# A change to a kernel

A Trainium2 kernel in raw Bass. Each change is traced through the code before it is run; then its result is given, and at the end why.

## The inputs

From the reference program:

~~~python
D_MODEL = 1024
BATCH = 1
SEQ = 256
DEPTH = 2
GRID_W = 64
CTX_LEN = 256
HEAD_DIM = 64
A_HEADS = 8
A_KV_HEADS = 2
B_HEADS = 8
NB_KH_MAX = 8
NB_KW = 16
C_HEADS = 16
C_KV_HEADS = 2
C_WINDOW = 128
Q_BLOCK = 128
D_FF = 2816
CONV_W = 3
ROPE_THETA = 10000.0
LN_EPS = 1e-5
RMS_EPS = 1e-6
NEG = -1e30
DN_ALPHA = (2 * DEPTH) ** 0.25
DN_BETA = (8 * DEPTH) ** -0.25
N_EVEN = (DEPTH + 1) // 2
N_ODD = DEPTH // 2
A_Q = A_HEADS * HEAD_DIM
A_KV = A_KV_HEADS * HEAD_DIM
B_W = B_HEADS * HEAD_DIM
EVEN_IN = A_Q + 2 * A_KV + 3 * B_W
EVEN_MIX = A_Q + B_W
C_Q = C_HEADS * HEAD_DIM
C_KV = C_KV_HEADS * HEAD_DIM
ODD_IN = C_Q + 2 * C_KV
ODD_MIX = C_Q
EPS = 1e-6
CONV_CH = 512
CONV_WIDTH = 31
N_HEADS = 8
V_DIM = 2 * HEAD_DIM
QK_W = N_HEADS * 2 * HEAD_DIM
ATTN_W = N_HEADS * V_DIM
ROPE_BASE = 10000.0
POOL_CH = 512
POOL_WINDOWS = (2, 4, 8, 16)
POOL_GROUP = POOL_CH // len(POOL_WINDOWS)
N_BRANCH = 3
D_FF_2 = -(-(8 * D_MODEL) // (3 * 256)) * 256
N_MOD = 6
COL_A = 0
def setup_inputs(seed=0):
    out = dict(first_inputs(seed))
    for name, value in second_inputs(seed + 1).items():
        if name != "x":
            out[name + "_2"] = value
    return out
def setup_inputs(seed=0):
    import zlib
    import numpy as np
    out = dict(_drawn_inputs(seed))
    spreads = {}
    factors = {'ctx': 4.601,
     'ada_b': 5.574,
     'ev_q_gain': 8.0,
     'ev_k_gain': 8.0,
     'ev_rpb': 8.0,
     'od_sink': 8.0,
     'ffn_conv_b': 8.0,
     'g_pre_mix_2': 6.291,
     'g_post_mix_2': 6.661,
     'b_gate_2': 8.0,
     'conv_b_2': 8.0,
     'conv_ln_g_2': 8.0,
     'conv_ln_b_2': 8.0,
     'lam_q1_2': 8.0,
     'lam_k1_2': 8.0,
     'lam_q2_2': 3.695,
     'lam_k2_2': 4.314,
     'subln_g_2': 8.0,
     'g_pre_ffn_2': 5.025,
     'g_post_ffn_2': 7.005}
    for name, (base, spread) in spreads.items():
        noise = np.random.default_rng([zlib.crc32(name.encode()), seed]).standard_normal(out[name].shape)
        drawn = base * np.exp(spread * noise) if base else spread * noise
        out[name] = __import__('jax').numpy.asarray(drawn.astype(out[name].dtype))
    for name, factor in factors.items():
        out[name] = (out[name] * factor).astype(out[name].dtype)
    return out
~~~

## The kernel

This version passes the check below. Parts that the changes do not touch are left out, as marked.

~~~python
from contextlib import ExitStack
import math
import numpy as np
import concourse.bass as bass
from concourse import mybir
F32 = mybir.dt.float32
F32R = mybir.dt.float32r
ALU = mybir.AluOpType
ACT = mybir.ActivationFunctionType
AX_X = mybir.AxisListType.X
P = 128
D = 1024
KC = D // P
S = 256
TOK = 2 * S
TT = TOK // P
HD = 64
# ... lines 18 to 36 left out
    at, out = 0, {}
# ... lines 38 to 41 left out
V1, NV1 = columns([("mod_b", 48), ("ln_g", 16), ("ln_b", 16), ("conv_w", 3 * 2 * FC), ("conv_b", 2 * FC),
                   ("q_gain", 1), ("k_gain", 1), ("sink", 16)])
# ... lines 44 to 54 left out
    def __init__(self, name, groups, tiles, n, emptied, kind="features", halved=True, source=None, first=0, skip=0):
        self.name, self.groups, self.tiles, self.n, self.kind, self.halved = name, groups, tiles, n, kind, halved
        self.emptied = emptied if isinstance(emptied, tuple) else (emptied, emptied)
        self.per = len(tiles)
        self.source, self.first, self.skip = source or name, first, skip
        self.bank = 4 if name.startswith("merge") else 0
        self.packed = name in ("down1_1", "up2_1", "down2_1")
        self.step = 8 if name.startswith("branch") else RING if self.per == 1 else 2
# ... lines 63 to 68 left out
    def modulation(b, l, *parts):
        plan.extend(Linear(f"mod{b}_{l}_{i}", 4, [8] * 4, 2, "vector", "rows", False) for i in parts)
# ... lines 71 to 114 left out
    slab, emptied, last, half = 0, {"scalar": 0, "vector": 0}, {i: None for i in (0, 1, 4, 5)}, 0
    for i, L in enumerate(plan):
        L.next = plan[i + 1] if i + 1 < len(plan) else None
        L.slab0, L.half0 = slab, half
        L.empty0 = dict(emptied)
        L.before = [last[L.bank], last[L.bank + 1]]
# ... lines 121 to 131 left out
    uses, last = [0] * (SPARE + WIDE), [0] * (SPARE + WIDE)
    for first, slots, start, parts, places in ((0, SPARE, 8, ("1_1_0",), [("mix1_0", g, 3) for g in (4, 5, 6)] + [("mix1_0", 7, 2), ("up1_0", 3, 5)]),
                          (0, SPARE, 8, ("2_1_0", "2_1_1"), [("merge_0", g, 1) for g in (5, 6, 7)] +
                           [("out_0", g, 2) for g in (4, 5, 6, 7)] + [("up2_0", 3, 21)]),
                          (SPARE, WIDE, 0, ("2_1_2",), [("branch_1", 3, WIDE), ("up2_1", 3, 2)])):
        slabs = iter([(part, k) for part in parts for k in range(16)])
        slot = first + start
        for name, g, count in places:
# ... lines 140 to 147 left out
def build(nc, T):
# ... lines 149 to 151 left out
    with ctx:
        def sem(name):
            return ctx.enter_context(nc.semaphore(name))
        bank = [ctx.enter_context(nc.psum_tensor(f"bank{i}", [P, 512], F32)) for i in range(8)]
# ... lines 156 to 160 left out
        def view(name, at, words, dt=F32):
# ... lines 162 to 169 left out
        QK_ = view("qk", R_2, 16 * TOK)
        VT_ = view("v_tokens", R_2 + 4 * 16 * TOK, TT * D)
        HF = view("h_space", R_H, KC * TOK)
        LF = view("l_space", R_L, KC * TOK)
        SC_ = view("conv_space", R_C, 8 * TOK)
        TMP_ = sb("tmp", 2 * TOK)
        RS_ = sb("rstd", TOK)
# ... lines 177 to 185 left out
        nsink = sb("minus_sink", 16)
        NS = 32
        smax = sb("smax", NS)
        ssum = sb("ssum", NS)
        srec = sb("srec", NS)
        ssink = sb("ssink", NS)
# ... lines 192 to 195 left out
        CL_ = view("conv_low", R_C, 8 * TOK, F32R)
# ... lines 197 to 199 left out
        X, QK, G, SC = chunks(X_, KC), chunks(QK_, 16), chunks(BIG, 24), chunks(SC_, 8)
        HH, HL, FH, FL, OH = chunks(HH_, KC), chunks(HL_, KC), chunks(FH_, FC), chunks(FL_, FC), chunks(OHL, 16)
        HS, O, CL = chunks(HF, KC), chunks(LF, KC), chunks(CL_, 8)
        CV, PM = SC[:, 0:4, :], SC[:, 4:8, :]
        TMP = chunks(TMP_, 2)
# ... lines 205 to 210 left out
        VT = VT_[:, :].rearrange("p (t d) -> p t d", t=TT)
        MOD = mod[:, :].rearrange("p (k j s) -> p k j s", k=4, s=2)
        MDS = mods[:, :].rearrange("p (l k c s) -> p l k c s", l=2, k=4, s=2)
# ... lines 214 to 216 left out
        PW = S + 2 * POOL_PAD
        PADS = BIG[:, 0:12 * PW]
        PP = PADS[:, 0:8 * PW].rearrange("p (c s n) -> p c s n", c=4, s=2)
# ... lines 220 to 222 left out
        BIAS = BIG[:, 13 * TOK:13 * TOK + 8 * 2 * S].rearrange("p (h q t) -> p h q t", h=8, q=2)
        MASKB = BIG[:, 22 * TOK:22 * TOK + 2 * S].rearrange("p (q t) -> p q t", q=2)
        MASKC = BIG[:, 23 * TOK:23 * TOK + 2 * S].rearrange("p (q t) -> p q t", q=2)
        COS, SIN = con[:, C_COS:C_COS + S], con[:, C_SIN:C_SIN + S]
        ONES, IDENT = con[:, C_ONE:C_ONE + P], con[:, C_ID:C_ID + P]
        def SELECT(q):
# ... lines 229 to 236 stand in the diff
        def vcol(layer, at, n=1):
            return vec[:, bass.ds(at + NV * (layer % 2), n)]
# ... lines 239 to 270 left out
        sc_done, nm_ready, ex_ready, pr_ready = sem("scores_done"), sem("max_ready"), sem("exp_ready"), sem("probs_ready")
        tr_done, pt_ready, pv_done, o_ready = sem("probs_turned"), sem("turned_copied"), sem("pv_done"), sem("o_ready")
# ... lines 273 to 288 left out
            def __init__(self, eng, s):
                self.eng, self.s, self.n = eng, s, 0
            def inc(self, ins):
                ins.then_inc(self.s, 1)
                self.n += 1
                return self.n
            def wait(self, n):
                self.eng.wait_ge(self.s, n)
            def link(self, ins):
                self.wait(self.inc(ins))
# ... lines 299 to 302 left out
            def __init__(self, L, g, u, turn):
                self.L, self.g, self.u, self.turn = L, g, u, turn
# ... lines 305 to 358 left out
        def begin(L, ahead, slabs=range(AHEAD_SLABS)):
            for k in slabs:
# ... lines 361 to 427 stand in the diff
            assert 3 * share["glu"] + 4 * share["p"] + 8 * share["q"] + 16 * share["kv"] + (last + 1) * share["gate"] >= 4 * (CONV_TAPS - 1)
        block = ctx.enter_context(nc.Block())
        @block.sync
        def _(sp):
            sp.dma_start(cvec[:, :], T["cvecs"]).then_inc(cvec_in, 16)
            for k in range(16):
                sp.dma_start(FIRST[:, k * SLAB * P:(k + 1) * SLAB * P],
                             T["w_mod1_0_0"][k // 4, k % 4]).then_inc(first_landed[k], 16)
            sp.dma_start(X[:, 0:2, :], T["x"][:, 0:2, :]).then_inc(x_in[0], 16)
            for L in ORDER:
                w = T["w_" + L.source]
                def load(at):
                    for j in range(L.per):
# ... lines 441 to 453 left out
                        for one in SPARE_LOADS.get((L.name, at.g), ()) if isinstance(at.g, int) else ():
                            _, slot, _, freed = SPARE_ORDER[one]
# ... lines 456 to 468 left out
        def _(pe):
# ... lines 470 to 548 left out
            def mod_slab(name, k):
                L = LIN["mod" + name]
                g, j = divmod(k, L.per)
                at = At(L, g, g % L.step, None)
                pe.wait_ge(*at.landed(j))
                slab = raw[:, at.slot(j):at.slot(j) + SLAB * P].rearrange("p (q n) -> p q n", q=4)
                mod_products(name, k, slab).then_inc(slab_done, 1)
# ... lines 556 to 628 left out
            def values_by_token(name, spaces, beside=None):
                L = LIN[name]
                at, tiles = L.empty0["scalar"], L.n // P
                def extra(g):
                    if g:
                        value_turn(spaces[(g - 1) % 2], at + g, tiles)
                    if beside is not None:
                        beside(g)
# ... lines 637 to 693 stand in the diff
            def coming():
# ... lines 695 to 704 left out
            def stored():
# ... lines 706 to 817 left out
            for l in range(2):
# ... lines 819 to 826 left out
                for i in range(3):
                    linear(f"gate_{l}_{i}", of_h(w), extra=lambda g: conv_norm(8 * i + g, l, w))
                n["pool"] += 4
                linear(f"group_{l}", lambda kc, at: PM[:, at.g, 0:w], [(pool_ready, n["pool"])])
                g4 = LIN[f"group_{l}"]
# ... lines 832 to 838 stand in the diff
                    if g == 0:
                        pe.wait_ge(h_ready, halves)
                        pe.wait_ge(rows_copied, n["rows"] + len(beside))
# ... lines 842 to 845 left out
                    if h > 1:
                        pe.wait_ge(h_ready, halves + h - 1)
# ... lines 848 to 903 left out
        def _(act):
# ... lines 905 to 952 left out
            def mod_copy(name):
                b, space, _ = MODS[name]
                if name == "1_0_0":
                    act.wait_ge(first_rows, 1)
                elif (name, 15) in SPARE_ORDER:
                    act.wait_ge(spare_done, SPARE_ORDER[name, 15][0])
                else:
                    act.wait_ge(slab_done, At(LIN["mod" + name], 3, 1, None).full())
                nc.scalar.copy(space[:, 0:256], bank[b][:, 0:256]).then_inc(rows_copied, 1)
# ... lines 962 to 998 left out
            def high_out(c):
                w = TOK if n["layer"] == 0 else S
                nc.scalar.copy(OH[:, c, 0:w], O[:, c, 0:w]).then_inc(hh_ready, 1)
# ... lines 1002 to 1120 left out
            def first_norm():
# ... lines 1122 to 1127 left out
                def high_normed(c):
# ... lines 1129 to 1133 left out
                    nc.scalar.copy(HH[:, c, :], O[:, c, :]).then_inc(hh_ready, 1)
                for c in range(KC):
                    n["norm"] += 1
                    act.wait_ge(norm_ready, n["norm"])
                    for s in range(1 + c % 2):
                        cols = slice(s * S, s * S + S)
                        ins = nc.scalar.activation(O[:, c, cols], X[:, c, cols], ACT.Identity,
                                                   scale=MDS[:, 0, 2, c, s:s + 1], bias=MDS[:, 0, 3, c, s:s + 1])
                    ins.then_inc(half_ready, 1)
                    if c == 0:
                        high_normed(0)
# ... lines 1145 to 1201 stand in the diff
            nc.scalar.activation(pairs, cvec[:, :].rearrange("p (k s) -> p k s", k=16), ACT.Silu).then_inc(silu_c, 1)
            act.wait_ge(vec_in, 32)
            act.wait_ge(small_ready, 3)
            for l in range(2):
                act.wait_ge(lam_ready, l + 1)
                nc.scalar.activation(small[:, 6 + 2 * l:8 + 2 * l], small[:, 2 + 2 * l:4 + 2 * l], ACT.Exp).then_inc(lam_exp, 1)
            mod_copy("1_0_0")
            for l in range(2):
                w, ns = (TOK, 2) if l == 0 else (S, 1)
                n["layer"] = l
                if l == 0:
                    modulate(0, 0, 0, 0, 2, False, LIN["ev_qk"])
                    def head_norm(g):
# ... lines 1215 to 1219 left out
                        if 0 <= j < 5:
# ... lines 1221 to 1223 left out
                            nc.scalar.activation(RS_[:, :], bank[6 + j % 2][:, :], ACT.Sqrt, scale=1.0 / HD,
                                                 bias=small[:, 1:2]).then_inc(hroot_ready, 1)
# ... lines 1226 to 1228 left out
                else:
                    copies("od_q", lambda at: G[:, at.g + 1, 0:S], lambda g: True, after=seam_od_after, between=seam_od)
                    copies("od_k", lambda at: G[:, at.g, :])
# ... lines 1232 to 1248 stand in the diff
                def ctx_modulated(g):
                    if 1 <= g < 5:
# ... lines 1251 to 1346 left out
            for l in range(2):
# ... lines 1348 to 1361 left out
                def gate(first, i):
                    def one(at):
                        act.wait_ge(slab_done, at.full())
                        nc.scalar.activation(G[:, at.g + first, 0:w], bank[at.u % 2][:, 0:w], ACT.Sigmoid,
                                             bias=vcol(l, at.g + (V2["b_gate"] + first))).then_inc(emptied["scalar"], 1)
# ... lines 1367 to 1379 left out
                def square_out(h):
                    for t in range(w // P):
                        cols = slice(t * P, t * P + P)
                        nc.scalar.activation(QK[:, h, cols], O[:, h, cols], ACT.Square,
                                             accum_out=ssink[:, 4 * h + t:4 * h + t + 1]).then_inc(sub_sq, 1)
# ... lines 1385 to 1389 left out
                def high_branch(first):
                    for c in range(first, first + 4):
                        nc.scalar.copy(HH[:, c, 0:w], SC[:, c, 0:w]).then_inc(hh_ready, 1)
                attend(f"diff_{l}", square_out)
                act.wait_ge(silu_c, 1 + 4 * (l + 1))
                high_branch(0)
# ... lines 1396 to 1405 stand in the diff
                act.wait_ge(sub_inverse, l + 1)
# ... lines 1407 to 1473 left out
        def _(dve):
# ... lines 1475 to 1680 left out
            def rope(chunk):
# ... lines 1682 to 1685 left out
                own.link(v.tensor_tensor(chunk, chunk, COS, ALU.mult))
                v.tensor_tensor(chunk, chunk, t, ALU.add).then_inc(rope_done, 1)
            def low_out(c):
# ... lines 1689 to 1760 stand in the diff
            quarters = IDENT.rearrange("p (i h g s) -> p i g h s", i=2, h=2, s=2)
# ... lines 1762 to 1766 left out
            v.tensor_scalar(nsink[:, :], vcol(1, V1["sink"], 16), -1.0, None, ALU.mult).then_inc(small_ready, 1)
            v.tensor_scalar(small[:, 13:14], vcol(0, V1["q_gain"]), SCALE, None, ALU.mult).then_inc(small_ready, 1)
# ... lines 1769 to 1779 left out
            for l in range(2):
                w, ns = (TOK, 2) if l == 0 else (S, 1)
                n["layer"] = l
                if l == 0:
# ... lines 1784 to 1798 left out
                    def bias_masked(at):
                        for h in range(2 * at.g, min(2 * at.g + 2, 8)):
                            v.tensor_tensor(BIAS[:, h, :, :], BIAS[:, h, :, :], MASKB, ALU.add).then_inc(bias_ready, 1)
# ... lines 1802 to 1805 left out
                else:
# ... lines 1807 to 1809 left out
                    products("od_q", between=seam_od)
                    n["x"] += KC
                    products("od_k", lambda at: turn_chunks((1, 2)))
# ... lines 1813 to 1819 stand in the diff
                        n["root"] += 1
                        n["stat"] += 1
                        dve.wait_ge(root_ready, n["root"])
                        v.reciprocal(RS_[:, S:TOK], RS_[:, S:TOK]).then_inc(ctx_inverse, 1)
# ... lines 1824 to 2334 left out
        for i, first in enumerate(GATES):
# ... lines 2336 to 2365 left out
        count = np.clip(t + w // 2, 0, S) - np.clip(t - w // 2, 0, S)
# ... lines 2367 to 2371 left out
    first = np.clip(col - 8, 0, GRID_W - 16)
    near = (col[None, :] >= first[:, None]) & (col[None, :] < first[:, None] + 16)
    window = np.abs(t[None, :] - t[:, None]) <= 128
# ... lines 2375 to 2387 left out
~~~

## The check

Each version is built for the chip and then run in the instruction-level simulator with its race detector on. The run must end, and the outputs must be finite and agree with the reference within bounds. A version can fail by a data race, a semaphore race, a deadlock, NaN or inf, wrong values, a read of memory that it has not written, or a refusal by the build. The simulator fills memory that was never written with NaN and refuses most reads of bytes that still belong to an earlier tile.

## Change 1, to the kernel above

~~~diff
--- before.py
+++ after.py
@@ -229,8 +229,9 @@
             return IDENT[:, 32 * q:32 * q + 1].to_broadcast([P, P])
         ROT, HEADS = con[:, C_ROT:C_ROT + P], con[:, C_HEAD:C_HEAD + P]
         PROB = [HS[:, i, :] for i in range(6)]
-        PROBT = [HS[:, 6 + i, :] for i in range(2)]
-        PAIR_PROBT = PROBT + [SC[:, 2 + i, :] for i in range(2)]
+        DIFF_PROBT = [HS[:, 6 + i, :] for i in range(2)] + [RS_[:, :], TMP[:, 1, :]]
+        HEAD_PROB = PROB + [SC[:, i, :] for i in range(2)]
+        HEAD_PROBT = [HS[:, 6 + i, :] for i in range(2)] + [SC[:, 2 + i, :] for i in range(4)] + [TMP[:, i, :] for i in range(2)]
         PAIR_SCORES = [bank[i] for i in (2, 3, 4, 1)]
         DIFF_SCORES = [bank[i] for i in (2, 3, 4, 0)]
         OUTB = bank[7]
@@ -361,67 +362,90 @@
                 ahead((At(L, k // L.per, k // L.per, None), k % L.per))
         def streams(ap, ns):
             return ap.rearrange("p (s n) -> p s n", s=ns)
-        def units_pair(qchunk, kchunk, chunk0, vcols, tiles, mask, sink, shared):
+        def pairs_of_heads(qchunk, kchunk, chunk0, vcols, tiles, mask, sink, shared):
             out = []
             for c in range(8 if sink else 4):
                 for qt in tiles:
                     keys = slice(0, TOK) if qt < 2 else slice(S, TOK)
-                    k0 = keys.start // P
+                    count, k0 = (keys.stop - keys.start) // P, keys.start // P
                     v0 = vcols + (0 if shared else c * P)
                     halves = [slice(HD * i, HD * i + HD) for i in range(2)]
                     out.append(dict(
-                        subs=[(G[rows, qchunk + c, qt * P:(qt + 1) * P], G[rows, kchunk + (0 if shared else c), keys])
-                              for rows in halves],
-                        T=keys.stop - keys.start, diff=False, sink=c if sink else None,
-                        masks=None if qt >= 2 or mask is None else [mask(2 * c + i, qt) for i in range(2)],
-                        v=[[VT[:, k0 + t, v0 + HD * i:v0 + HD * i + HD] for t in range((keys.stop - keys.start) // P)]
-                           for i in range(2)],
-                        rows=halves, out=O[:, chunk0 + c, qt * P:(qt + 1) * P]))
+                        subs=[[(G[rows, qchunk + c, t * P:(t + 1) * P], G[rows, kchunk + (0 if shared else c), keys])
+                               for rows in halves] for t in (qt, qt + 1)],
+                        T=count * P, sink=c if sink else None,
+                        masks=None if qt >= 2 or mask is None else [[mask(2 * c + i, t) for i in range(2)] for t in (qt, qt + 1)],
+                        v=[[VT[:, k0 + t, v0 + HD * i:v0 + HD * i + HD] for t in range(count)] for i in range(2)],
+                        rows=halves, out=O[:, chunk0 + c, qt * P:(qt + 2) * P]))
             return out
-        def units_diff(tiles):
+        def pairs_of_maps(tiles):
             out = []
             for h in range(8):
                 for qt in tiles:
                     keys = slice(0, TOK) if qt < 2 else slice(S, TOK)
-                    k0 = keys.start // P
-                    subs = [(QK[HD * i:HD * i + HD, h, qt * P:(qt + 1) * P], QK[HD * i:HD * i + HD, 8 + h, keys])
-                            for i in range(2)]
-                    out.append(dict(subs=subs, T=keys.stop - keys.start, masks=None, diff=True, sink=None,
-                                    v=[[VT[:, k0 + t, h * P:(h + 1) * P] for t in range((keys.stop - keys.start) // P)]],
-                                    rows=[slice(0, P)], out=O[:, h, qt * P:(qt + 1) * P]))
+                    count, k0 = (keys.stop - keys.start) // P, keys.start // P
+                    out.append(dict(
+                        subs=[[(QK[HD * i:HD * i + HD, h, t * P:(t + 1) * P], QK[HD * i:HD * i + HD, 8 + h, keys])
+                               for i in range(2)] for t in (qt, qt + 1)],
+                        T=count * P, masks=None, sink=None, v=[[VT[:, k0 + t, h * P:(h + 1) * P] for t in range(count)]],
+                        rows=[slice(0, P)], out=O[:, h, qt * P:(qt + 2) * P]))
             return out
+        class Attention:
+            def __init__(self, pairs, diff, beside, rounds):
+                self.pairs, self.diff, self.beside, self.rounds = pairs, diff, beside, rounds
+                self.sets, self.stores = (1, 2) if diff else (2, 1)
+                self.scores = DIFF_SCORES if diff else PAIR_SCORES
+                self.probt = DIFF_PROBT if diff else HEAD_PROBT
+                self.tiles, self.first, self.owner = [], [], []
+                for j, pair in enumerate(pairs):
+                    uses = [(0,), (1,)] if pair["T"] == TOK else [(0, 1)]
+                    self.tiles.append(uses)
+                    self.first.append(len(self.owner))
+                    self.owner += [j] * len(uses)
+                self.count, self.uses = len(pairs), len(self.owner)
+            def prob(self, s, i):
+                if self.diff:
+                    return PROB[s % 2] if i == 0 else PROB[2 + s % 4]
+                return HEAD_PROB[(2 * s + i) % 8]
+            def of(self, j):
+                return [(self.first[j] + k, xs) for k, xs in enumerate(self.tiles[j])]
+            def slabs(self, j):
+                part, step = divmod(j, self.rounds)
+                return min(16 * len(self.beside), 16 * part + 16 * step // self.rounds)
+            def copied(self, j):
+                if j and self.slabs(j) % 16 == 0 and self.slabs(j) > self.slabs(j - 1):
+                    return self.beside[self.slabs(j) // 16 - 1]
+        BESIDE = {"block1": ("1_0_1", "1_0_2", "1_1_1"), "window": ("2_0_0", "1_1_2"),
+                  "diff_0": ("2_0_1", "2_0_2"), "diff_1": ()}
         ATT = {
-            "block1": units_pair(0, 4, 0, 0, range(4), None, False, True) +
-                      units_pair(5, 9, 4, P, range(4), lambda h, qt: BIAS[:, h, qt, :], False, False),
-            "window": units_pair(1, 0, 0, 0, range(2), lambda h, qt: MASKC[:, qt, :], True, True),
-            "diff_0": units_diff(range(4)),
-            "diff_1": units_diff(range(2)),
+            "block1": Attention(pairs_of_heads(0, 4, 0, 0, (0, 2), None, False, True) +
+                                pairs_of_heads(5, 9, 4, P, (0, 2), lambda h, qt: BIAS[:, h, qt, :], False, False),
+                                False, BESIDE["block1"], 5),
+            "window": Attention(pairs_of_heads(1, 0, 0, 0, (0,), lambda h, qt: MASKC[:, qt, :], True, True),
+                                False, BESIDE["window"], 4),
+            "diff_0": Attention(pairs_of_maps((0, 2)), True, BESIDE["diff_0"], 7),
+            "diff_1": Attention(pairs_of_maps((0,)), True, BESIDE["diff_1"], 7),
         }
-        AHEAD = 2
         SUMS = {"down1_1": 0, "up2_1": KC - 2, "down2_1": KC + 2 * FC - 4}
         def side_by_side(at):
             return at.L.packed and not (isinstance(at.g, int) and at.g < 2)
         BY_POOL = (1, 3, 5, 7)
         SEAM_NORMS = {"od": 2 * KC, "up": 3 * KC}
-        MODS = {"2_0_1": (1, TMP[:, 0, :], 7), "2_0_2": (1, TMP[:, 1, :], 6),
+        MODS = {"2_0_1": (1, TMP[:, 0, 0:S], 7), "2_0_2": (1, TMP[:, 0, S:TOK], 6),
                 "1_1_0": (5, SC[:, 7, :], 5), "2_1_1": (5, SC[:, 6, :], 5),
-                "1_0_1": (0, SC[:, 6, :], 5), "1_0_2": (0, SC[:, 7, :], 6), "1_1_1": (0, SC[:, 4, :], 4),
+                "1_0_1": (0, SC[:, 6, 0:S], 5), "1_0_2": (0, SC[:, 7, :], 6), "1_1_1": (0, SC[:, 6, S:TOK], 4),
                 "1_1_2": (0, SC[:, 7, :], 4), "2_0_0": (0, SC[:, 6, :], 6)}
         for name in ("1_0_0", "2_1_0", "2_1_2"):
             MODS[name] = (6, SC[:, 7, :], 6)
-        BESIDE = {"block1": ("1_0_1", "1_0_2", "1_1_1"), "window": ("2_0_0", "1_1_2"),
-                  "diff_0": ("2_0_1", "2_0_2"), "diff_1": ()}
         def columns_of(name):
             return bank[MODS[name][2]][:, 0:32]
-        def mods_until(units, slabs, u):
-            if slabs == 48:
-                return min(2 * u, 16 + u)
-            return min(slabs, u * slabs // (len(units) - (2 if units[0]["diff"] else 0)))
-        BRANCH_FROM = {"diff_0": 30, "diff_1": 2}
-        CHUNKS = {"block1": (4, 0), "window": (2, 0), "diff_0": (4, 0), "diff_1": (2, 0)}
-        def chunk_over(name, u):
-            per, first = CHUNKS[name]
-            return first + u // per - 1 if u >= 0 and u % per == 0 and first + u // per else None
+        BRANCH_FROM = {"diff_0": 15, "diff_1": 1}
+        CHUNKS = {"block1": (2, 6), "window": (1, 4), "diff_0": (2, 6), "diff_1": (1, 5)}
+        def chunks_left(name):
+            return range(CHUNKS[name][1], KC)
+        def chunk_over(name, j):
+            per, last = CHUNKS[name]
+            return j // per if j >= 0 and j % per == per - 1 and j // per < last else None
         TAP_SHARE = [{"glu": 6, "p": 2, "q": 2, "kv": 0, "gate": 5}, {"glu": 4, "p": 2, "q": 3, "kv": 1, "gate": 4}]
         CONV_DONE = [15, 15]
         for share, last in zip(TAP_SHARE, CONV_DONE):
@@ -637,57 +661,71 @@
                 linear(name, of_h(L.n, L.first), extra=extra)
                 value_turn(spaces[(L.groups - 1) % 2], at + L.groups, tiles)
             def attend(name):
-                units, beside = ATT[name], BESIDE[name]
-                diff = units[0]["diff"]
-                sets = 1 if diff else 2
-                banks, probt = (DIFF_SCORES, PROBT) if diff else (PAIR_SCORES, PAIR_PROBT)
-                slabs = 16 * len(beside)
-                j0, u0, t0 = n["sub"], n["unit"], n["turned"]
-                def scores(u):
-                    if u >= 2:
-                        pe.wait_ge(ex_ready, j0 + 2 * u - 2)
-                    for i, (q, k) in enumerate(units[u]["subs"]):
-                        pe.matmul(banks[(2 * u + i) % 4][:, 0:units[u]["T"]], q, k, start=True, stop=True).then_inc(sc_done, 1)
-                def turn(u):
-                    for i in range(sets):
-                        k = sets * u + i
-                        pe.wait_ge(pr_ready, t0 + k + 1)
-                        if k >= 2:
-                            pe.wait_ge(pt_ready, t0 + k - 1)
-                        src = PROB[(2 * u + 2 - sets + i) % 6]
-                        for t in range(units[u]["T"] // P):
-                            ins = pe.transpose(bank[5 + k % 2][:, t * P:(t + 1) * P], src[:, t * P:(t + 1) * P], IDENT)
-                        ins.then_inc(tr_done, 1)
-                def values(u):
-                    pe.wait_ge(pt_ready, t0 + sets * (u + 1))
-                    if u0 + u:
-                        pe.wait_ge(o_ready, u0 + u)
-                    unit = units[u]
-                    last = unit["T"] // P - 1
-                    for t in range(last + 1):
-                        for i, rows in enumerate(unit["rows"]):
-                            p = probt[(sets * u + i) % len(probt)][:, t * P:(t + 1) * P]
-                            if diff:
-                                ins = pe.matmul(OUTB[:, 0:P], p, unit["v"][i][t], start=(t == 0), stop=(t == last))
-                            else:
-                                ins = pe.matmul(OUTB[rows, 0:P], unit["v"][i][t], p, start=(t == 0), stop=(t == last))
+                A = ATT[name]
+                e0, t0, p0, o0 = n["exps"], n["turned"], n["pair"], n["stored"]
+                def scores(j):
+                    pair = A.pairs[j]
+                    w = pair["T"]
+                    for s, tiles in A.of(j):
+                        if s >= 2:
+                            pe.wait_ge(ex_ready, e0 + 2 * s - 2)
+                        for x in tiles:
+                            first = tiles.index(x) * w
+                            for i, (q, k) in enumerate(pair["subs"][x]):
+                                ins = pe.matmul(A.scores[(2 * s + i) % 4][:, first:first + w], q, k, start=True, stop=True)
+                                if x == tiles[-1]:
+                                    ins.then_inc(sc_done, 1)
+                def turn(j):
+                    for s, _ in A.of(j):
+                        for i in range(2 - A.sets, 2):
+                            k = A.sets * s + i - (2 - A.sets)
+                            pe.wait_ge(pr_ready, t0 + k + 1)
+                            if k >= 2:
+                                pe.wait_ge(pt_ready, t0 + k - 1)
+                            src = A.prob(s, i)
+                            for t in range(TT):
+                                ins = pe.transpose(bank[5 + k % 2][:, t * P:(t + 1) * P], src[:, t * P:(t + 1) * P], IDENT)
+                            ins.then_inc(tr_done, 1)
+                def values(j):
+                    pair, uses = A.pairs[j], A.of(j)
+                    pe.wait_ge(pt_ready, t0 + A.sets * (uses[-1][0] + 1))
+                    if o0 or j >= 2:
+                        pe.wait_ge(o_ready, o0 + A.stores * max(j - 1, 0))
+                    last = pair["T"] // P - 1
+                    for s, tiles in uses:
+                        for x in tiles:
+                            cols = slice((j % 2) * S + x * P, (j % 2) * S + x * P + P)
+                            for t in range(last + 1):
+                                for i, rows in enumerate(pair["rows"]):
+                                    b = tiles.index(x) * (last + 1) + t
+                                    p = A.probt[(A.sets * s + i) % len(A.probt)][:, b * P:(b + 1) * P]
+                                    if A.diff:
+                                        ins = pe.matmul(OUTB[:, cols], p, pair["v"][i][t], start=(t == 0), stop=(t == last))
+                                    else:
+                                        ins = pe.matmul(OUTB[rows, cols], pair["v"][i][t], p, start=(t == 0), stop=(t == last))
                     ins.then_inc(pv_done, 1)
-                for u in range(AHEAD):
-                    scores(u)
-                for u in range(len(units)):
-                    if u + AHEAD < len(units):
-                        scores(u + AHEAD)
-                    for k in range(mods_until(units, slabs, u), mods_until(units, slabs, u + 1)):
+                def modulation(j):
+                    for k in range(A.slabs(j), A.slabs(j + 1)):
                         if k and k % 16 == 0:
                             pe.wait_ge(rows_copied, n["rows"] + k // 16)
-                        mod_slab(beside[k // 16], k % 16)
-                    turn(u)
-                    if u:
-                        values(u - 1)
-                values(len(units) - 1)
-                n["sub"] += len(units) * 2
-                n["unit"] += len(units)
-                n["turned"] += len(units) * sets
+                        mod_slab(A.beside[k // 16], k % 16)
+                scores(0)
+                for j in range(A.count):
+                    if j + 1 < A.count:
+                        scores(j + 1)
+                    if A.diff:
+                        modulation(j)
+                        turn(j)
+                    else:
+                        turn(j)
+                        modulation(j)
+                    if j:
+                        values(j - 1)
+                values(A.count - 1)
+                n["exps"] += 2 * A.uses
+                n["turned"] += A.sets * A.uses
+                n["pair"] += A.count
+                n["stored"] += A.stores * A.count
             def chunk_ready(count=KC):
                 n["h"] += count
                 return [(h_ready, n["h"])]
@@ -832,7 +870,7 @@
                 pe.wait_ge(root_ready, ROOTS + 7 * l + 2)
                 pe.wait_ge(emptied["scalar"], g4.empty0["scalar"] + 4)
                 attend(f"diff_{l}")
-                pe.wait_ge(o_ready, n["unit"])
+                pe.wait_ge(o_ready, n["stored"])
                 beside = BESIDE[f"diff_{l}"]
                 halves = chunk_ready()[0][1]
                 def head(g):
@@ -1145,57 +1183,64 @@
                     elif c > 1:
                         high_normed(c - 1)
                 high_normed(KC - 1)
-            def attend(name, finish, vl=0):
-                units, beside = ATT[name], BESIDE[name]
-                diff = units[0]["diff"]
-                sets = 1 if diff else 2
-                banks, probt = (DIFF_SCORES, PROBT) if diff else (PAIR_SCORES, PAIR_PROBT)
-                copied = {next(u for u in range(len(units)) if mods_until(units, 16 * len(beside), u) >= 16 * (i + 1)): part
-                          for i, part in enumerate(beside[:-1])}
-                j0, u0, t0 = n["sub"], n["unit"], n["turned"]
-                def exps(u):
-                    unit = units[u]
-                    for i in range(2):
-                        j = 2 * u + i
-                        act.wait_ge(nm_ready, j0 + j + 1)
-                        if u >= 3:
-                            act.wait_ge(tr_done, t0 + sets * (u - 3) + (1 if diff else i + 1))
-                        m = smax[:, j % NS:j % NS + 1]
-                        if unit["sink"] is not None:
-                            nc.scalar.activation(ssink[:, j % NS:j % NS + 1], vcol(vl, V1["sink"] + unit["sink"] + 8 * i),
-                                                 ACT.Exp, bias=m)
-                        nc.scalar.activation(PROB[j % 6][:, 0:unit["T"]], banks[j % 4][:, 0:unit["T"]], ACT.Exp,
-                                             bias=m,
-                                             accum_out=ssum[:, j % NS:j % NS + 1]).then_inc(ex_ready, 1)
-                def copy(u):
-                    w = units[u]["T"]
-                    for i in range(sets):
-                        k = sets * u + i
-                        act.wait_ge(tr_done, t0 + k + 1)
-                        if u >= 2:
-                            act.wait_ge(pv_done, u0 + u - 1)
-                        nc.scalar.copy(probt[k % len(probt)][:, 0:w], bank[5 + k % 2][:, 0:w]).then_inc(pt_ready, 1)
-                for u in range(AHEAD):
-                    exps(u)
-                for u in range(len(units)):
-                    if u in copied:
-                        mod_copy(copied[u])
-                    if u + AHEAD < len(units):
-                        exps(u + AHEAD)
-                    if u == BRANCH_FROM.get(name):
+            def attend(name, finish, vl=0, between=None):
+                A = ATT[name]
+                m0, t0, p0, o0 = n["exps"], n["turned"], n["pair"], n["stored"]
+                def exps(j):
+                    pair = A.pairs[j]
+                    w = pair["T"]
+                    for s, tiles in A.of(j):
+                        for i in range(2):
+                            act.wait_ge(nm_ready, m0 + 2 * s + i + 1)
+                            if A.diff and i == 0:
+                                if s >= 2:
+                                    act.wait_ge(pr_ready, t0 + s - 1)
+                            elif s >= 4:
+                                act.wait_ge(tr_done, t0 + A.sets * (s - 4) + (1 if A.diff else i + 1))
+                            for x in tiles:
+                                at = (4 * j + 2 * i + x) % NS
+                                m, first = smax[:, at:at + 1], tiles.index(x) * w
+                                if pair["sink"] is not None:
+                                    nc.scalar.activation(ssink[:, at:at + 1], vcol(vl, V1["sink"] + pair["sink"] + 8 * i),
+                                                         ACT.Exp, bias=m)
+                                ins = nc.scalar.activation(A.prob(s, i)[:, first:first + w],
+                                                           A.scores[(2 * s + i) % 4][:, first:first + w], ACT.Exp,
+                                                           bias=m, accum_out=ssum[:, at:at + 1])
+                            ins.then_inc(ex_ready, 1)
+                def copy(j):
+                    for s, _ in A.of(j):
+                        for i in range(A.sets):
+                            k = A.sets * s + i
+                            act.wait_ge(tr_done, t0 + k + 1)
+                            if k >= len(A.probt):
+                                act.wait_ge(pv_done, p0 + A.owner[(k - len(A.probt)) // A.sets] + 1)
+                            nc.scalar.copy(A.probt[k % len(A.probt)], bank[5 + k % 2][:, :]).then_inc(pt_ready, 1)
+                exps(0)
+                for j in range(A.count):
+                    part = A.copied(j)
+                    if part is not None:
+                        mod_copy(part)
+                    if A.diff and j + 1 < A.count:
+                        exps(j + 1)
+                    if j == BRANCH_FROM.get(name):
                         begin(LIN["branch" + name[4:]], ahead)
-                    if not diff and u == len(units) - 1:
+                    if not A.diff and j == A.count - 1:
                         begin(LIN[f"mix1_{vl}"], ahead, (0,))
-                    copy(u)
-                    c = chunk_over(name, u - 2)
+                    copy(j)
+                    if not A.diff and j + 1 < A.count:
+                        exps(j + 1)
+                    if between is not None:
+                        between(j)
+                    c = chunk_over(name, j - 3)
                     if c is not None:
-                        act.wait_ge(o_ready, u0 + u - 2)
+                        act.wait_ge(o_ready, o0 + A.stores * (j - 2))
                         finish(c)
-                if beside and not diff:
-                    mod_copy(beside[-1])
-                n["sub"] += len(units) * 2
-                n["unit"] += len(units)
-                n["turned"] += len(units) * sets
+                if A.beside and not A.diff and A.copied(A.count - 1) != A.beside[-1]:
+                    mod_copy(A.beside[-1])
+                n["exps"] += 2 * A.uses
+                n["turned"] += A.sets * A.uses
+                n["pair"] += A.count
+                n["stored"] += A.stores * A.count
             act.wait_ge(cvec_in, 16)
             act.wait_ge(padded_clear, 1)
             pairs = padded[:, MOD_AT:NPADDED].rearrange("p (k r) -> p k r", k=16)[:, :, 0:2]
@@ -1232,17 +1277,16 @@
                     values_by_token("od_v", VALUES1)
                     for c in range(KC):
                         gain_after(1, 0, c)
-                    def high_and_ctx(c):
-                        high_out(c)
-                        if c == 2:
+                    def ctx_squares(j):
+                        if j == 2:
                             act.wait_ge(ctx_in, 16)
-                        if 2 <= c < 6:
-                            for k in range(2 * c - 4, 2 * c - 2):
+                        if 2 <= j < 6:
+                            for k in range(2 * j - 4, 2 * j - 2):
                                 nc.scalar.activation(O[:, k, S:TOK], X[:, k, S:TOK], ACT.Square).then_inc(pool_sq, 1)
-                    attend("window", high_and_ctx, l)
+                    attend("window", high_out, l, ctx_squares)
                 begin(LIN[f"mix1_{l}"], ahead, (1,))
-                act.wait_ge(o_ready, n["unit"])
-                for c in range(7 - l, KC):
+                act.wait_ge(o_ready, n["stored"])
+                for c in chunks_left(("block1", "window")[l]):
                     high_out(c)
                 if l == 1:
                     root(5, S, 1.0 / D, 1, first=S)
@@ -1396,10 +1440,10 @@
                 if l == 0:
                     mod_copy("2_0_2")
                 act.wait_ge(emptied["scalar"], LIN[f"group_{l}"].empty0["scalar"] + 4)
-                act.wait_ge(pv_done, n["unit"])
+                act.wait_ge(pv_done, n["pair"])
                 high_branch(4)
-                act.wait_ge(o_ready, n["unit"])
-                for h in range(7 - l, 8):
+                act.wait_ge(o_ready, n["stored"])
+                for h in chunks_left(f"diff_{l}"):
                     square_out(h)
                 act.wait_ge(sub_sq, (32, 48)[l])
                 nc.scalar.activation(smax[:, :], ssink[:, :], ACT.Sqrt, scale=1.0 / P, bias=small[:, 1:2]).then_inc(sub_root, 1)
@@ -1689,72 +1733,83 @@
                 w = TOK if n["layer"] == 0 else S
                 low(lambda _: OH[:, 8 + c, :], lambda _: O[:, c, :], lambda _: OH[:, c, :], 1, w)
             def attend(name, lam=None, finish=None, opens=None):
-                units = ATT[name]
-                banks = DIFF_SCORES if units[0]["diff"] else PAIR_SCORES
-                j0, u0 = n["sub"], n["unit"]
-                def maxima(u):
-                    unit = units[u]
-                    w = unit["T"]
-                    for i in range(2):
-                        j = 2 * u + i
-                        dve.wait_ge(sc_done, j0 + j + 1)
-                        sc = banks[j % 4]
-                        if unit["masks"] is not None:
-                            own.link(v.tensor_tensor(sc[:, 0:S], sc[:, 0:S], unit["masks"][i], ALU.add))
-                        m = smax[:, j % NS:j % NS + 1]
-                        ins = v.reduce_max(m, sc[:, 0:w], AX_X, negate=True)
-                        if unit["sink"] is not None:
-                            own.link(ins)
-                            k = unit["sink"] + 8 * i
-                            ins = v.tensor_scalar(m, m, nsink[:, k:k + 1], None, ALU.min)
-                        ins.then_inc(nm_ready, 1)
-                def normalise(u):
-                    unit = units[u]
-                    w, j = unit["T"], 2 * u
-                    dve.wait_ge(ex_ready, j0 + j + 2)
-                    cols = slice(j % NS, j % NS + 2)
-                    if unit["sink"] is not None:
-                        own.link(v.tensor_tensor(ssum[:, cols], ssum[:, cols], ssink[:, cols], ALU.add))
-                    own.link(v.reciprocal(srec[:, cols], ssum[:, cols]))
-                    p0, r0 = PROB[j % 6][:, 0:w], srec[:, j % NS:j % NS + 1]
-                    p1, r1 = PROB[(j + 1) % 6][:, 0:w], srec[:, j % NS + 1:j % NS + 2]
-                    if not unit["diff"]:
-                        v.tensor_scalar(p0, p0, r0, None, ALU.mult).then_inc(pr_ready, 1)
-                        v.tensor_scalar(p1, p1, r1, None, ALU.mult).then_inc(pr_ready, 1)
+                A = ATT[name]
+                e0, p0 = n["exps"], n["pair"]
+                def maxima(j):
+                    pair = A.pairs[j]
+                    w = pair["T"]
+                    for s, tiles in A.of(j):
+                        for i in range(2):
+                            dve.wait_ge(sc_done, e0 + 2 * s + i + 1)
+                            sc, at = A.scores[(2 * s + i) % 4], (4 * j + 2 * i + tiles[0]) % NS
+                            if pair["masks"] is not None:
+                                own.link(v.tensor_tensor(sc[:, 0:S], sc[:, 0:S], pair["masks"][tiles[0]][i], ALU.add))
+                            m = smax[:, at:at + len(tiles)]
+                            ins = v.reduce_max(m, sc[:, :] if len(tiles) == 1 else streams(sc[:, :], 2), AX_X, negate=True)
+                            if pair["sink"] is not None:
+                                own.link(ins)
+                                k = pair["sink"] + 8 * i
+                                ins = v.tensor_scalar(m, m, nsink[:, k:k + 1], None, ALU.min)
+                            ins.then_inc(nm_ready, 1)
+                def normalise(j):
+                    pair = A.pairs[j]
+                    w = pair["T"]
+                    at = 4 * j % NS
+                    for s, tiles in A.of(j):
+                        dve.wait_ge(ex_ready, e0 + 2 * s + 2)
+                        cols = slice(at + tiles[0], at + 4, 2) if len(tiles) == 1 else slice(at, at + 4)
+                        if pair["sink"] is not None:
+                            own.link(v.tensor_tensor(ssum[:, cols], ssum[:, cols], ssink[:, cols], ALU.add))
+                        own.link(v.reciprocal(srec[:, cols], ssum[:, cols]))
+                        if A.diff:
+                            for x in tiles:
+                                s0, r1 = ssum[:, at + x:at + x + 1], srec[:, at + 2 + x:at + 3 + x]
+                                ins = v.scalar_tensor_tensor(r1, s0, lam, r1, ALU.mult, ALU.mult)
+                                own.inc(ins)
+                            own.wait(own.n)
+                            for x in tiles:
+                                first = tiles.index(x) * w
+                                p0, p1 = A.prob(s, 0)[:, first:first + w], A.prob(s, 1)[:, first:first + w]
+                                ins = v.scalar_tensor_tensor(p1, p1, srec[:, at + 2 + x:at + 3 + x], p0, ALU.mult, ALU.add)
+                            ins.then_inc(pr_ready, 1)
+                            continue
+                        for i in range(2):
+                            for x in tiles:
+                                p = A.prob(s, i)[:, tiles.index(x) * w:tiles.index(x) * w + w]
+                                ins = v.tensor_scalar(p, p, srec[:, at + 2 * i + x:at + 2 * i + x + 1], None, ALU.mult)
+                            ins.then_inc(pr_ready, 1)
+                def store(j):
+                    dve.wait_ge(pv_done, p0 + j + 1)
+                    first, out = (j % 2) * S, A.pairs[j]["out"]
+                    if not A.diff:
+                        v.tensor_copy(out, OUTB[:, first:first + S]).then_inc(o_ready, 1)
                         return
-                    s0 = ssum[:, j % NS:j % NS + 1]
-                    own.link(v.scalar_tensor_tensor(r1, s0, lam, r1, ALU.mult, ALU.mult))
-                    v.scalar_tensor_tensor(p1, p1, r1, p0, ALU.mult, ALU.add).then_inc(pr_ready, 1)
-                def store(u):
-                    dve.wait_ge(pv_done, u0 + u + 1)
-                    if units[u]["diff"]:
-                        r0 = srec[:, 2 * u % NS:2 * u % NS + 1]
-                        v.tensor_scalar(units[u]["out"], OUTB[:, 0:P], r0, None, ALU.mult).then_inc(o_ready, 1)
-                    else:
-                        v.tensor_copy(units[u]["out"], OUTB[:, 0:P]).then_inc(o_ready, 1)
-                for u in range(AHEAD):
-                    maxima(u)
-                normalise(0)
-                for u in range(len(units)):
-                    if u + AHEAD < len(units):
-                        maxima(u + AHEAD)
-                    if u + 1 < len(units):
-                        normalise(u + 1)
-                    if u:
-                        store(u - 1)
-                    c = chunk_over(name, u - 3)
+                    for x in range(2):
+                        r0 = srec[:, (4 * j + x) % NS:(4 * j + x) % NS + 1]
+                        v.tensor_scalar(out[:, x * P:x * P + P], OUTB[:, first + x * P:first + x * P + P], r0, None,
+                                        ALU.mult).then_inc(o_ready, 1)
+                maxima(0)
+                for j in range(A.count):
+                    normalise(j)
+                    if j + 1 < A.count:
+                        maxima(j + 1)
+                    if j >= 2:
+                        store(j - 2)
+                    c = chunk_over(name, j - 4)
                     if finish is not None and c is not None:
                         finish(c)
-                    if u == BRANCH_FROM.get(name):
+                    if j == BRANCH_FROM.get(name):
                         begin(LIN["branch" + name[4:]], ahead)
-                    if opens is not None and u == len(units) - 1:
+                    if opens is not None and j == A.count - 1:
                         begin(LIN[opens], ahead, (0,))
-                store(len(units) - 1)
-                n["sub"] += len(units) * 2
-                n["unit"] += len(units)
+                store(A.count - 2)
+                store(A.count - 1)
+                n["exps"] += 2 * A.uses
+                n["pair"] += A.count
+                n["stored"] += A.stores * A.count
                 if opens is not None:
                     begin(LIN[opens], ahead, (1,))
-                dve.wait_ge(o_ready, n["unit"])
+                dve.wait_ge(o_ready, n["stored"])
             v.memset(padded[:, :], 0.0).then_inc(padded_clear, 1)
             v.memset(bank[6][:, 0:256], 0.0).then_inc(rows_clear, 1)
             dve.wait_ge(const_in, 16)
@@ -1813,7 +1868,7 @@
                     products("od_v", lambda at: turn_chunks((0, 3)))
                     turn_chunks(range(4, 9))
                     attend("window", finish=low_out, opens="mix1_1")
-                for c in range(7 - l, KC):
+                for c in chunks_left(("block1", "window")[l]):
                     low_out(c)
                 def ctx_normed(g):
                     if g == 0:
~~~

### Trace

**Step 1. The hunks in order.**
- Line 229: `PROBT` and `PAIR_PROBT` become `DIFF_PROBT` (HS6, HS7, RS_, TMP1), `HEAD_PROB` (HS0-5, SC0, SC1) and `HEAD_PROBT` (HS6, HS7, SC2-5, TMP0, TMP1).
- Line 361: units become pairs of query tiles. Adds class `Attention` with `prob`, `of`, `slabs` and `copied`; changes the `MODS` spaces (`2_0_1`, `2_0_2`, `1_0_1`, `1_1_1`), `BRANCH_FROM` and `CHUNKS`.
- Line 637: PE `attend`; banks 1-4 or 0 for scores, 5 and 6 for turns, 7 for output; waits on ex_ready, pr_ready, pt_ready, o_ready and rows_copied.
- Line 832: an o_ready total.
- Line 1145: ACT `attend`, with `exps`, `copy` and `mod_copy`.
- Lines 1232, 1396: `ctx_squares`, leftover chunks, pv_done and o_ready totals.
- Line 1689: DVE `attend`. Line 1813: leftover chunks.

**Step 2. Shapes and statistics columns.**
A pair with T=512 has uses `[(0,), (1,)]`; one with T=256 has `[(0, 1)]`. For T=256, scores go to columns 0:256 and 256:512. `streams(sc, 2)` reduces to [P,2] into `smax[:, at:at+2]` with at = 4j+2i. ACT reads `4 * j + 2 * i + x`, the same columns. For T=512, `slice(at + tiles[0], at + 4, 2)` gives at+x and at+2+x, matching. With NS=32, eight pairs are held. Block b = index*(last+1)+t agrees with the four transposed blocks. Masks occur only where qt < 2, hence on one-tile uses. These agree.

**Step 3. Score banks and probability ring.**
Does `scores` overwrite a bank that ACT still reads? Use s waits for `e0 + 2 * s - 2`, which is both exps of use s-2, the previous user of banks (2s+i)%4. In diff, PROB[s%2] waits for pr_ready `t0 + s - 1`, the normalise of s-2. PROB[2+s%4] waits for tr_done of s-4. For heads the ring of 8 waits for tr_done 2(s-4)+i+1. The counts close this.

**Step 4. Transposed ring.**
Copy k waits for pv_done of `owner[(k - len(probt)) // sets] + 1`. In the window at j=2, k=8 needs owner[0]+1 = 1, so values(0), which PE issues in iteration 1 before turn(2). In block1, uses alternate 2,1,2,1; a double pair's second use looks back to pair j-2. There is no cycle.
New operands SC0, SC1, SC4, SC5, TMP and RS_ are SBUF. Their first writes follow nm_ready or tr_done, hence earlier DVE and PE work on their queues. `1_1_1` left SC4 for SC6's upper half, and `2_0_2` left TMP1 for TMP0's upper half, so these rows no longer meet the ring.

**Step 5. Loop order as a possible deadlock.**
Heads: PE issues scores(j+1), turn(j), modulation(j), values(j-1). ACT runs copy(j), exps(j+1). DVE runs normalise(j), maxima(j+1), store(j-2). scores(1), s=3 needs ex_ready 4, given by exps(0). turn(0) needs normalise(0). values(j-1) needs store(j-3), issued in DVE iteration j-1. Low chunks at j-4 follow ACT's finish at its iteration j-1. Diff puts exps(j+1) before copy(j), needing normalise(j) and maxima(j+1), both free of copy(j). No cycle in the printed lines; how ctx_in is gated is left out.

**Step 6. Chunk totals.**
block1 and diff_0: 16 pairs, chunks 0..5 inside, 6 and 7 left. window: 0..3 inside, 4..7 left. diff_1: 0..4 inside, 5..7 left. On DVE, block1 reaches j-4 = 11, c=5, and window reaches 3. Each chunk is done once.

**Step 7. Output bank 7.**
Removed: `pe.wait_ge(o_ready, u0 + u)` before each values, which put store(u-1) ahead of values(u).
New: values(j) waits for `o0 + A.stores * max(j - 1, 0)`, which is stores of pairs 0..j-2. Take the window, o0 > 0, j=3: the wait is o0+2, covering stores of pairs 0 and 1. Store(2) needs only pv_done p0+3, raised by values(2). So PE may write `OUTB[rows, 256:512]` for pair 3 while DVE reads `OUTB[:, 0:256]` for pair 2.
Does another wait order them? PE reaches values(3) in iteration 4, after scores(5) and turn(4). Turn(4) needs normalise(4) on DVE. DVE's store(2) stands after normalise(4) and maxima(5), so the pr_ready increment precedes store(2). The pt_ready waits come from ACT copies, which need no store of pair 2. Nothing closes it.
The bytes differ, but the bank and quadrants are the same. The Trainium skill's PSUM page says a TensorE write and a VectorE read on one bank and quadrant at once collide even at disjoint columns, and that guarding must be by bank. Each start flag clears bits over the bank on the quadrants that its matmul writes, but the other half's sums are finished, so values are not lost that way.

**Step 8. Modulation slabs and row copies.**
block1, rounds 5: slabs(5)=16, slabs(10)=32, slabs(15)=48. copied(15) is the last part, and the final guard prevents a second copy. window, rounds 4: slabs(4)=16, slabs(7)=28, so the last part is copied after the loop. Both are right.
diff_0, rounds 7: slabs(7)=16; slabs(13)=16+96//7=29; slabs(14)=32. So `copied(14)` returns `beside[1]`, `"2_0_2"`, and ACT copies it inside the loop. After attend, the unchanged line `if l == 0: mod_copy("2_0_2")` copies it again. The old dict took only `beside[:-1]`.
Thus rows_copied receives three increments for diff_0 where PE counts `n["rows"] + len(beside)`, two. The second copy's bytes are identical.

**Step 9. What the surplus does.**
Can the branch overwrite bank 1 before the second copy reads it? Its head also waits `h_ready, halves`; the lines giving h_ready are mostly left out, though `high_branch(4)` follows the second copy on ACT. That probably covers it. Later rows_copied waits can be met one copy early: the next PE turn of rows, or the next accumulation into that bank, may precede ACT's real copy. In diff_1 `beside` is empty, so the surplus is not consumed there. The later readers are left out, so whether each has another guard cannot be shown. All increments come from ACT in order, so this would show as unordered data access, not a hang.

**Step 10. Weighing.**
The clearest fault is bank 7: PE writes one half while DVE may read the other, unordered in all four attentions, first in block1. The duplicate copy of `2_0_2` comes later and leads towards the same class. Deadlock, shape and ring checks closed. The doubt is whether the detector judges PSUM by bank or by bytes, and whether later row waits have slack. The forecast is an unordered access reported by the race detector.

Verdict before the run: it fails with a data race (chance of passing: 27 in 100).

### Result

The version failed with a data race.

~~~text
PsumBankConflict: PSUM bank conflict (core 0): PE WRITE(bank7) and the earlier DVE READ(bank7) both use PSUM bank 7, partitions 0-31, and nothing orders them: the earlier instruction is DVE instruction #116 and engine PE is only synchronized with DVE instructions through #113.
Prior Instruction I-19584 : DVE TensorCopy wait:S[pv_done]>=1 out=[dt.float32@l_space_54_set:[[4096, 128], [1, 256]]] in=[dt.float32@bank7_set:[[512, 128], [1, 256]]]  update:S[o_ready]++1
Current Instruction I-2416 :  PE Matmult wait:S[turned_copied]>=6 out=[dt.float32@bank7_set+256:[[512, 64], [1, 128]]] in=[dt.float32@conv_space_55_set+2048:[[4096, 128], [1, 128]], dt.float32@v_tokens_52_set+2048:[[4096, 128], [1, 64]]] start_tensor_calc=True stop_tensor_calc=False tile_size=(128, 64) tile_position=(0, 0) 
~~~

## Trying a fix

Step 7 names this fault. DVE's store of pair 0 (`pv_done>=1`) reads bank7 while PE starts pair 1 at +256 after `turned_copied>=6`; PE is synchronized only through #113, not #116. A wait for every earlier store is needed. Step 8's second `2_0_2` copy goes too.

~~~diff
--- before.py
+++ after.py
@@ -690,6 +690,6 @@
                     pair, uses = A.pairs[j], A.of(j)
                     pe.wait_ge(pt_ready, t0 + A.sets * (uses[-1][0] + 1))
-                    if o0 or j >= 2:
-                        pe.wait_ge(o_ready, o0 + A.stores * max(j - 1, 0))
+                    if o0 or j:
+                        pe.wait_ge(o_ready, o0 + A.stores * j)
                     last = pair["T"] // P - 1
                     for s, tiles in uses:
@@ -1438,6 +1438,4 @@
                 act.wait_ge(silu_c, 1 + 4 * (l + 1))
                 high_branch(0)
-                if l == 0:
-                    mod_copy("2_0_2")
                 act.wait_ge(emptied["scalar"], LIN[f"group_{l}"].empty0["scalar"] + 4)
                 act.wait_ge(pv_done, n["pair"])
~~~

Each `values(j)` now follows the stores of pairs 0 to j-1. PE iteration j needs store(j-2), which DVE issues in its iteration j after normalise(j) and maxima(j+1); neither needs values(j-1), so no cycle appears. Without the second copy, diff_0 makes the two rows_copied increments that PE counts. The main risk is a later fault hidden so far: RS_, TMP or SC rows shared with left-out lines. Chance of passing: 60 in 100.

The patched version deadlocked.

~~~text
DeadlockException: Deadlock detected!
simulate(): machine quiescent with 27 timeline(s) still parked — deadlock:
  core 0 I-16667: parked on SemWait { wait: SyncWait { sync_type: semaphore, id: 120, ant_name: Some("slab_landed0"), wait_mode: sem_ge_imm, wait_value: Some(848), wait_reg: None }, receive_overhead_ns: 8 }
  core 0 I-16669: parked on DeviceAcquire { device: Engine { engine: Activation, component: WAIT_STAGE }, role: OTHER, parts: DeviceParts { mask: 65535, mode: 0 } }
  core 0 I-20746: parked on SemWait { wait: SyncWait { sync_type: semaphore, id: 171, ant_name: Some("weights_high_ready"), wait_mode: sem_ge_imm, wait_value: Some(129), wait_reg: None }, receive_overhead_ns: 7 }
  core 0 I-20748: parked on DeviceAcquire { device: Engine { engine: DVE, component: WAIT_STAGE }, role: OTHER, parts: DeviceParts { mask: 65535, mode: 0 } }
[cut]
~~~

### A second try, on top of the first

The bank 7 report is gone; a deadlock that it hid now shows, or its first try fell short of one. The printed lines fit the window. There `slabs(7)` is 28 and `slabs(8)` is 32, so PE leaves four slabs to `modulation(7)`, after `turn(7)`. That turn makes four sets and needs `pt_ready` from ACT's `copy(7)`. ACT first runs `begin(LIN["mix1_1"], ahead, (0,))`, likely parked on `slab_landed0`: SP likely cannot load mix1_1 until the last modulation slabs are read. DVE, opening mix1_1, likely waits on `weights_high_ready` for ACT. The old loop put all slabs of a unit before its turn; change 1 reversed that for heads. The last pair's slabs must precede its turn. Rounds of 3 would make the final guard copy `1_1_2` twice. The message is cut, so the PE and SP rows are unseen.

~~~diff
--- before.py
+++ after.py
@@ -714,5 +714,5 @@
                     if j + 1 < A.count:
                         scores(j + 1)
-                    if A.diff:
+                    if A.diff or j == A.count - 1:
                         modulation(j)
                         turn(j)
~~~

At the window's j=7 PE reads slabs 28 to 31 with no wait for `copy(7)` and no rows_copied wait, since none is a multiple of 16. SP can then load mix1_1, ACT leaves `begin` and copies, and DVE follows. In block1 `modulation(15)` is empty, and the diff order is unchanged. The risks are that the parked rows belong to another linear, whose gating is left out, or that a later unordered access shows. Chance of passing: 64 in 100.

The patched version passed the check.

The runs confirm the o_ready order for bank 7 and that the last pair's slabs go before its turn; no chip ran it. Both faults are cured; `values(j)` no longer overlaps `store(j-1)`, so the halves of `OUTB` gain no overlap. That SP held back mix1_1 was a guess at left-out lines. "must precede its turn" is too strong: ACT could copy before `begin`. No run tested the removed copy alone.

## Why change 1 failed

**Bank 7.** The rule is bank and quadrant, not address, in the checker's report and in the Trainium skill's PSUM page alike. The removed `pe.wait_ge(o_ready, u0 + u)` kept each values after every earlier store. The new guard `if o0 or j >= 2:` is false at j=1 with o0=0; later trips wait only for stores through j-2. By that page a chip is harmed when the accesses overlap: error 1004 and wrong data read.

**The deadlock.** An engine that opens the next linear before it copies a turn must not depend on slabs that PE reads after that turn, if the turn itself needs that copy, as the window's last turn with its four sets does. The old loop read the slabs of a unit before `turn(u)`, so ACT could open `mix1_1` ahead of its last copy. For heads the change put them after the turn, and only the window has slabs left for its last pair. The passing run fits this; what gates the loads of `mix1_1` is left out, so that link is likely, not shown.

The trace in hindsight. The forecast was right. Step 7 decided it, naming the missing store wait and the shared bank. Its example is `values(3)` against `store(2)` in the window; the first meeting is `values(1)` against `store(0)` in `block1`, where no o_ready wait exists at all.

Step 5's "s=3 needs ex_ready 4" holds for the window; in `block1` pair 1 is s=2 and needs 2. Step 5 also found no cycle, but left out ACT's `begin` and PE's slabs after the last turn. Step 8 gave slabs(7)=28 and judged only the row copy. The deadlock appeared once bank 7 was ordered.

The result settles the first of step 10's two doubts: the detector judges by bank and partitions. Whether later row waits have slack was not shown. Step 10's "Deadlock, shape and ring checks closed" is false for the deadlock. Step 8's duplicate is real by the code (three increments against two counted). The patched version lacks it, since the outer `mod_copy("2_0_2")` is gone. Its effect was not run alone; step 9 rests on left-out lines and a guess ("probably covers it").

To carry over. When an output PSUM bank is split into halves to let a matmul run ahead of its evacuation, check that something still orders the matmul after every earlier read of that bank by another engine in the quadrants that the matmul writes, because disjoint columns do not protect it. When slab reads move behind a turn, check also the last trip, where another engine may open the next linear before it copies that turn.
